# Filler matmuls around the first projection tiles of each later sublayer, to keep the tensor engine busy through the norm hand-over

A Trainium2 kernel in raw Bass, reviewed for correctness before it was run.

## The reference

~~~python
import math
import jax, jax.numpy as jnp
from jax import lax
import numpy as np
D_MODEL = 1024
BATCH = 1
SEQ = 256
DEPTH = 2
N_META = 16
D_FF = 2816
NORM_EPS = 1e-6
RET_HEADS = 4
RET_DK = 128
RET_DV = 128
RET_CHUNK = 128
GDN_HEADS = 4
GDN_DK = 128
GDN_DV = 128
GDN_CONV = 4
GDN_CHUNK = 64
GDN_QKV = 2 * GDN_HEADS * GDN_DK + GDN_HEADS * GDN_DV
SWA_HEADS = 8
SWA_KV_HEADS = 2
SWA_DH = 64
SWA_WINDOW = 128
SB_HEADS = 8
SB_DH = 64
ATT_BLOCK = 128
AB_WIDTHS = (RET_HEADS * RET_DK, RET_HEADS * RET_DK, RET_HEADS * RET_DV, RET_HEADS * RET_DV,
             GDN_QKV, GDN_HEADS * GDN_DV, GDN_HEADS, GDN_HEADS)
AB_IN = 2 * RET_HEADS * RET_DK + 2 * RET_HEADS * RET_DV + GDN_QKV + GDN_HEADS * GDN_DV + 2 * GDN_HEADS
AB_OUT = RET_HEADS * RET_DV + GDN_HEADS * GDN_DV
CD_WIDTHS = (SWA_HEADS * SWA_DH, SWA_KV_HEADS * SWA_DH, SWA_KV_HEADS * SWA_DH,
             SB_HEADS * SB_DH, SB_HEADS * SB_DH, SB_HEADS * SB_DH)
CD_IN = SWA_HEADS * SWA_DH + 2 * SWA_KV_HEADS * SWA_DH + 3 * SB_HEADS * SB_DH
CD_OUT = SWA_HEADS * SWA_DH + SB_HEADS * SB_DH
kernel_name = "hybrid_retention_gdn_swa_stickbreak_macaron"
def rms_norm(x, g):
    xf = x.astype(jnp.float32)
    y = xf * lax.rsqrt(jnp.mean(xf * xf, axis=-1, keepdims=True) + NORM_EPS)
    return (y * g.astype(jnp.float32)).astype(x.dtype)
def l2_normalize(x):
    return x * lax.rsqrt(jnp.sum(x * x, axis=-1, keepdims=True) + NORM_EPS)
def swiglu(x, w_gate, w_up, w_down):
    return (jax.nn.silu(x @ w_gate) * (x @ w_up)) @ w_down
def split_cols(t, widths):
    return jnp.split(t, np.cumsum(widths)[:-1].tolist(), axis=-1)
def pad_front(t, n):
    return jnp.pad(t, [(0, 0), (n, 0)] + [(0, 0)] * (t.ndim - 2))
def rotate_pairs(x, pos):
    d = x.shape[-1]
    inv_freq = 1.0 / (10000.0 ** jnp.linspace(0.0, 1.0, d // 2, dtype=jnp.float32))
    ang = pos[:, None] * inv_freq[None, :]
    cos = jnp.cos(ang)[None, :, None, :]
    sin = jnp.sin(ang)[None, :, None, :]
    x1, x2 = x[..., 0::2], x[..., 1::2]
    return jnp.stack([x1 * cos - x2 * sin, x2 * cos + x1 * sin], axis=-1).reshape(x.shape)
def causal_depthwise_conv(x, w):
    K, ch = w.shape
    return lax.conv_general_dilated(x, w[:, None, :], window_strides=(1,), padding=[(K - 1, 0)],
                                    dimension_numbers=('NWC', 'WIO', 'NWC'), feature_group_count=ch)
def retention_chunked(q, k, v):
    B, Lp, H, dk = q.shape
    dv = v.shape[-1]
    C = RET_CHUNK
    N = Lp // C
    q = q.reshape(B, N, C, H, dk)
    k = k.reshape(B, N, C, H, dk)
    v = v.reshape(B, N, C, H, dv)
    log_gamma = jnp.log1p(-jnp.exp2(-5.0 - jnp.arange(H, dtype=jnp.float32)))
    idx = jnp.arange(C, dtype=jnp.float32)
    diff = idx[:, None] - idx[None, :]
    intra_decay = jnp.where(diff >= 0, jnp.exp(jnp.maximum(diff, 0.0) * log_gamma[:, None, None]), 0.0)
    scores = jnp.einsum('bnihd,bnjhd->bnhij', q, k) * intra_decay
    intra = jnp.einsum('bnhij,bnjhe->bnihe', scores, v)
    zeta = jnp.exp((C - 1.0 - idx)[:, None] * log_gamma[None, :])
    xi = jnp.exp((idx + 1.0)[:, None] * log_gamma[None, :])
    kv = jnp.einsum('bnjhd,bnjhe->bnhde', k * zeta[..., None], v)
    chunk_decay = jnp.exp(C * log_gamma)[:, None, None]
    def step(S, kv_n):
        return S * chunk_decay + kv_n, S
    _, s_prev = lax.scan(step, jnp.zeros_like(kv[:, 0]), jnp.moveaxis(kv, 1, 0))
    s_prev = jnp.moveaxis(s_prev, 0, 1)
    cross = jnp.einsum('bnihd,bnhde->bnihe', q * xi[..., None], s_prev)
    return (intra + cross).reshape(B, Lp, H, dv)
def gated_delta_chunked(q, k, v, g, beta):
    B, Lp, H, dk = q.shape
    dv = v.shape[-1]
    C = GDN_CHUNK
    N = Lp // C
    def chunks(t):
        return jnp.moveaxis(t.reshape((B, N, C, H) + t.shape[3:]), 2, 3)
    q = chunks(q) * dk ** -0.5
    k = chunks(k)
    v = chunks(v)
    g = chunks(g)
    beta = chunks(beta)
    g_cum = jnp.cumsum(g, axis=-1)
    idx = jnp.arange(C)
    incl = idx[:, None] >= idx[None, :]
    strict = idx[:, None] > idx[None, :]
    gdiff = g_cum[..., :, None] - g_cum[..., None, :]
    decay = jnp.where(incl, jnp.exp(jnp.where(incl, gdiff, 0.0)), 0.0)
    k_beta = k * beta[..., None]
    a_mat = jnp.where(strict, jnp.einsum('bnhid,bnhjd->bnhij', k_beta, k) * decay, 0.0)
    system = a_mat + jnp.eye(C, dtype=a_mat.dtype)
    rhs = jnp.concatenate([v * beta[..., None], k_beta * jnp.exp(g_cum)[..., None]], axis=-1)
    sol = lax.linalg.triangular_solve(system, rhs, left_side=True, lower=True, unit_diagonal=True)
    u_vec, w_vec = sol[..., :dv], sol[..., dv:]
    qk = jnp.where(incl, jnp.einsum('bnhid,bnhjd->bnhij', q, k) * decay, 0.0)
    q_dec = q * jnp.exp(g_cum)[..., None]
    g_last = g_cum[..., -1]
    k_tail = k * jnp.exp(g_last[..., None] - g_cum)[..., None]
    def step(S, xs):
        u_n, w_n, qk_n, qd_n, kt_n, gl_n = xs
        v_new = u_n - jnp.einsum('bhcd,bhde->bhce', w_n, S)
        o_n = jnp.einsum('bhcd,bhde->bhce', qd_n, S) + jnp.einsum('bhij,bhje->bhie', qk_n, v_new)
        S = S * jnp.exp(gl_n)[..., None, None] + jnp.einsum('bhcd,bhce->bhde', kt_n, v_new)
        return S, o_n
    xs = tuple(jnp.moveaxis(t, 1, 0) for t in (u_vec, w_vec, qk, q_dec, k_tail, g_last))
    _, o = lax.scan(step, jnp.zeros((B, H, dk, dv), q.dtype), xs)
    return jnp.moveaxis(o, 0, 1).transpose(0, 1, 3, 2, 4).reshape(B, Lp, H, dv)
def swa_sink_attention(q, k, v, sinks):
    B, Lp, HQ, dh = q.shape
    HKV = k.shape[2]
    G = HQ // HKV
    BLK = ATT_BLOCK
    NB = Lp // BLK
    pad = BLK - N_META
    qb = q.reshape(B, NB, BLK, HKV, G, dh) * dh ** -0.5
    kb = k.reshape(B, NB, BLK, HKV, dh)
    vb = v.reshape(B, NB, BLK, HKV, dh)
    shift = ((0, 0), (1, 0), (0, 0), (0, 0), (0, 0))
    k_prev = jnp.pad(kb, shift)[:, :-1]
    v_prev = jnp.pad(vb, shift)[:, :-1]
    meta_k = jnp.broadcast_to(k[:, None, pad:BLK], (B, NB, N_META, HKV, dh))
    meta_v = jnp.broadcast_to(v[:, None, pad:BLK], (B, NB, N_META, HKV, dh))
    keys = jnp.concatenate([meta_k, k_prev, kb], axis=2)
    vals = jnp.concatenate([meta_v, v_prev, vb], axis=2)
    blocks = jnp.arange(NB)
    qpos = blocks[:, None] * BLK + jnp.arange(BLK)[None, :]
    kpos = (blocks[:, None] - 1) * BLK + jnp.arange(2 * BLK)[None, :]
    dpos = qpos[:, :, None] - kpos[:, None, :]
    band = (dpos >= 0) & (dpos < SWA_WINDOW) & (kpos[:, None, :] >= BLK)
    meta_vis = (pad + jnp.arange(N_META))[None, None, :] <= qpos[:, :, None]
    mask = jnp.concatenate([jnp.broadcast_to(meta_vis, (NB, BLK, N_META)), band], axis=-1)
    s = jnp.einsum('bnqhgd,bnkhd->bnhgqk', qb, keys)
    s = jnp.where(mask[None, :, None, None], s, -jnp.inf)
    sink = jnp.broadcast_to(sinks.astype(s.dtype).reshape(1, 1, HKV, G, 1, 1), s.shape[:-1] + (1,))
    p = jax.nn.softmax(jnp.concatenate([s, sink], axis=-1), axis=-1)[..., :-1]
    o = jnp.einsum('bnhgqk,bnkhd->bnqhgd', p, vals)
    return o.reshape(B, Lp, HQ, dh)
def stick_breaking_attention(q, k, v):
    B, Lp, H, dh = q.shape
    BLK = ATT_BLOCK
    NB = Lp // BLK
    pad = BLK - N_META
    kpos = jnp.arange(Lp)
    qb = jnp.moveaxis(q.reshape(B, NB, BLK, H, dh), 1, 0)
    scale = dh ** -0.5
    def block(args):
        q_blk, n = args
        qpos = n * BLK + jnp.arange(BLK)
        valid = (kpos[None, :] < qpos[:, None]) & (kpos[None, :] >= pad)
        z = jnp.einsum('bqhd,bkhd->bhqk', q_blk, k) * scale
        log_beta = jax.nn.log_sigmoid(z)
        log_1m_beta = jnp.where(valid, jax.nn.log_sigmoid(-z), 0.0)
        log_stick = lax.cumsum(log_1m_beta, axis=3, reverse=True) - log_1m_beta
        a = jnp.where(valid, jnp.exp(log_beta + log_stick), 0.0)
        return jnp.einsum('bhqk,bkhd->bqhd', a, v)
    o = lax.map(block, (qb, jnp.arange(NB)))
    return jnp.moveaxis(o, 0, 1).reshape(B, Lp, H, dh)
def mixer_ab(u, w_in, conv_w, a_log, dt_bias, out_norm, w_out):
    B, L, _ = u.shape
    f32 = jnp.float32
    rq, rk, rv, rg, gqkv, gz, gb, ga = split_cols(u @ w_in, AB_WIDTHS)
    pos = jnp.arange(L, dtype=f32)
    rq = rotate_pairs(rq.astype(f32).reshape(B, L, RET_HEADS, RET_DK), pos)
    rk = rotate_pairs(rk.astype(f32).reshape(B, L, RET_HEADS, RET_DK), pos) * RET_DK ** -0.5
    rv = rv.astype(f32).reshape(B, L, RET_HEADS, RET_DV)
    rpad = RET_CHUNK - N_META
    ret = retention_chunked(pad_front(rq, rpad), pad_front(rk, rpad), pad_front(rv, rpad))[:, rpad:]
    mu = jnp.mean(ret, axis=-1, keepdims=True)
    var = jnp.mean(jnp.square(ret - mu), axis=-1, keepdims=True)
    ret = ((ret - mu) * lax.rsqrt(var + NORM_EPS)).reshape(B, L, -1) * jax.nn.silu(rg.astype(f32))
    qkv = jax.nn.silu(causal_depthwise_conv(gqkv.astype(f32), conv_w.astype(f32)))
    gq, gk, gv = split_cols(qkv, (GDN_HEADS * GDN_DK, GDN_HEADS * GDN_DK, GDN_HEADS * GDN_DV))
    gq = l2_normalize(gq.reshape(B, L, GDN_HEADS, GDN_DK))
    gk = l2_normalize(gk.reshape(B, L, GDN_HEADS, GDN_DK))
    gv = gv.reshape(B, L, GDN_HEADS, GDN_DV)
    beta = jax.nn.sigmoid(gb.astype(f32))
    g = -jnp.exp(a_log.astype(f32)) * jax.nn.softplus(ga.astype(f32) + dt_bias.astype(f32))
    gpad = GDN_CHUNK - N_META
    o = gated_delta_chunked(*(pad_front(t, gpad) for t in (gq, gk, gv, g, beta)))[:, gpad:]
    o = rms_norm(o, out_norm) * jax.nn.silu(gz.astype(f32).reshape(B, L, GDN_HEADS, GDN_DV))
    mixed = jnp.concatenate([ret, o.reshape(B, L, -1)], axis=-1).astype(u.dtype)
    return mixed @ w_out
def mixer_cd(u, w_in, sinks, w_out):
    B, L, _ = u.shape
    pad = ATT_BLOCK - N_META
    Lp = L + pad
    cq, ck, cv, sq, sk, sv = [pad_front(t.astype(jnp.float32), pad) for t in split_cols(u @ w_in, CD_WIDTHS)]
    swa = swa_sink_attention(cq.reshape(B, Lp, SWA_HEADS, SWA_DH), ck.reshape(B, Lp, SWA_KV_HEADS, SWA_DH),
                             cv.reshape(B, Lp, SWA_KV_HEADS, SWA_DH), sinks)
    sb = stick_breaking_attention(sq.reshape(B, Lp, SB_HEADS, SB_DH), sk.reshape(B, Lp, SB_HEADS, SB_DH),
                                  sv.reshape(B, Lp, SB_HEADS, SB_DH))
    mixed = jnp.concatenate([swa.reshape(B, Lp, -1), sb.reshape(B, Lp, -1)], axis=-1)[:, pad:]
    return mixed.astype(u.dtype) @ w_out
def setup_inputs(seed: int = 0) -> dict:
    key = jax.random.key(seed)
    ks = jax.random.split(key, 16)
    f32 = jnp.float32
    n_even = (DEPTH + 1) // 2
    n_odd = DEPTH // 2
    def dense(k, shape, fan_in):
        return jax.random.normal(k, shape, f32) * fan_in ** -0.5
    x = jax.random.normal(ks[0], (BATCH, SEQ, D_MODEL), f32)
    meta_tokens = jax.random.normal(ks[1], (N_META, D_MODEL), f32)
    norm_gains = 1.0 + 0.01 * jax.random.normal(ks[2], (DEPTH, 6, D_MODEL), f32)
    ffn_w_gate = dense(ks[3], (DEPTH, 2, D_MODEL, D_FF), D_MODEL)
    ffn_w_up = dense(ks[4], (DEPTH, 2, D_MODEL, D_FF), D_MODEL)
    ffn_w_down = dense(ks[5], (DEPTH, 2, D_FF, D_MODEL), D_FF)
    ab_w_in = dense(ks[6], (n_even, D_MODEL, AB_IN), D_MODEL)
    ab_conv_w = dense(ks[7], (n_even, GDN_CONV, GDN_QKV), GDN_CONV)
    ab_a_log = jnp.log(jax.random.uniform(ks[8], (n_even, GDN_HEADS), f32, 1.0, 16.0))
    dt = jnp.exp(jax.random.uniform(ks[9], (n_even, GDN_HEADS), f32, math.log(1e-3), math.log(1e-1)))
    ab_dt_bias = dt + jnp.log(-jnp.expm1(-dt))
    ab_out_norm = 1.0 + 0.01 * jax.random.normal(ks[10], (n_even, GDN_DV), f32)
    ab_w_out = dense(ks[11], (n_even, AB_OUT, D_MODEL), AB_OUT)
    cd_w_in = dense(ks[12], (n_odd, D_MODEL, CD_IN), D_MODEL)
    cd_sinks = jax.random.normal(ks[13], (n_odd, SWA_HEADS), f32)
    cd_w_out = dense(ks[14], (n_odd, CD_OUT, D_MODEL), CD_OUT)
    return {"x": x, "meta_tokens": meta_tokens, "norm_gains": norm_gains,
            "ffn_w_gate": ffn_w_gate, "ffn_w_up": ffn_w_up, "ffn_w_down": ffn_w_down,
            "ab_w_in": ab_w_in, "ab_conv_w": ab_conv_w, "ab_a_log": ab_a_log, "ab_dt_bias": ab_dt_bias,
            "ab_out_norm": ab_out_norm, "ab_w_out": ab_w_out,
            "cd_w_in": cd_w_in, "cd_sinks": cd_sinks, "cd_w_out": cd_w_out}
def reference(x, meta_tokens, norm_gains, ffn_w_gate, ffn_w_up, ffn_w_down,
              ab_w_in, ab_conv_w, ab_a_log, ab_dt_bias, ab_out_norm, ab_w_out,
              cd_w_in, cd_sinks, cd_w_out):
    B = x.shape[0]
    meta = jnp.broadcast_to(meta_tokens[None].astype(x.dtype), (B, N_META, D_MODEL))
    h = jnp.concatenate([meta, x], axis=1)
    for i in range(DEPTH):
        g = norm_gains[i]
        j = i // 2
        y = swiglu(rms_norm(h, g[0]), ffn_w_gate[i, 0], ffn_w_up[i, 0], ffn_w_down[i, 0])
        h = h + 0.5 * rms_norm(y, g[1])
        u = rms_norm(h, g[2])
        if i % 2 == 0:
            y = mixer_ab(u, ab_w_in[j], ab_conv_w[j], ab_a_log[j], ab_dt_bias[j], ab_out_norm[j], ab_w_out[j])
        else:
            y = mixer_cd(u, cd_w_in[j], cd_sinks[j], cd_w_out[j])
        h = h + rms_norm(y, g[3])
        y = swiglu(rms_norm(h, g[4]), ffn_w_gate[i, 1], ffn_w_up[i, 1], ffn_w_down[i, 1])
        h = h + 0.5 * rms_norm(y, g[5])
    return h[:, N_META:]
_drawn_inputs = setup_inputs
def setup_inputs(seed=0):
    import zlib
    import numpy as np
    out = dict(_drawn_inputs(seed))
    spreads = {}
    factors = {'ab_out_norm': 8.0, 'cd_sinks': 8.0}
    for name, (base, spread) in spreads.items():
        noise = np.random.default_rng([zlib.crc32(name.encode()), seed]).standard_normal(out[name].shape)
        drawn = base * np.exp(spread * noise) if base else spread * noise
        out[name] = __import__('jax').numpy.asarray(drawn.astype(out[name].dtype))
    for name, factor in factors.items():
        out[name] = (out[name] * factor).astype(out[name].dtype)
    return out
~~~

## The kernel before

This version passed the check below.

Parts that the change does not touch are left out, as marked.

~~~python
from contextlib import ExitStack
import concourse.bass as bass
from concourse import mybir
import numpy as np
F32 = mybir.dt.float32
F32R = mybir.dt.float32r
ALU = mybir.AluOpType
ACT = mybir.ActivationFunctionType
AX = mybir.AxisListType
P = 128
N_META = 16
SEQ = 256
T = N_META + SEQ
D = 1024
KD = D // P
FF = 2816
KF = FF // P
EPS = 1e-6
CB = 256
KH = KF // 2
RAW = KH * CB
NRAW = 4
NW = 2
NPAIR = FF // CB
NBLK = D // CB
BANK = 512
LN_HALF = float(np.log(0.5))
LN_QSCALE = float(-0.5 * np.log(128.0))
EXP_SET = "natural_log_exp_and_others"
SILU_SET = "silu_and_others"
AB_IN = 4104
CD_IN = 2304
AB_CHUNKS = AB_IN // CB
CD_CHUNKS = CD_IN // CB
SUBLAYERS = [("ffn", 0), ("ab", 0), ("ffn", 0), ("ffn", 1), ("cd", 1), ("ffn", 1)]
SIZES = {"ffn": 2 * NPAIR + 2 * NBLK, "ab": AB_CHUNKS + NBLK, "cd": CD_CHUNKS + NBLK}
HR = HG = 4
TAIL = 32
TP = 2 * P + TAIL
N_MASKS = 8
UPPER, UPPER32, LOWER, LOWER32, DIAG16, MERGE = 0, 1, 2, 3, 4, 5
TOK = [(0, P), (P, P), (2 * P, T - 2 * P)]
AB_FIRST = {"rq": 0, "rk": 512, "rv": 1024, "rg": 1536, "gq": 2048, "gk": 2560, "gv": 3072, "gz": 3584}
AB_ROLE = [("rq", 0), ("rq", 1), ("rk", 0), ("rk", 1), ("rv", 0), ("rv", 1), ("gk", 0), ("rg", 0),
           ("gk", 1), ("rg", 1), ("gq", 0), ("gz", 0), ("gq", 1), ("gz", 1), ("gv", 0), ("gv", 1)]
AB_CONV = [n for n, (what, _) in enumerate(AB_ROLE) if what in ("gq", "gk", "gv")]
AB_GATES = [n for n, (what, _) in enumerate(AB_ROLE) if what in ("rg", "gz")]
AB_ROT, AB_V = range(0, 4), range(4, 6)
HS, DH = 8, 64
WINDOW = 128
NEG = -1e30
SB_TILES = [(0, 0), (P, P), (T - P, 2 * P)]
SBW = sum(T - q0 for _, q0 in SB_TILES)
CD_ORDER = [3, 5, 4, 6, 2, 0, 1, 7, 8]
# ... lines 55 to 85 left out
class Steps:
# ... lines 87 to 92 left out
    def enter(self, i, steps):
        self.loop, self.until = i * steps, self.n + steps
    def leave(self, steps, count):
        assert self.n == self.until
        self.n += steps * (count - 1)
        self.loop = 0
def build(nc, a, c, out):
# ... lines 100 to 110 left out
    def sem(name):
        return ctx.enter_context(nc.semaphore(name))
    with ctx:
# ... lines 114 to 122 left out
        rstd = sb("rstd", [2, T])
        ident = sb("ident", [P])
        ones = sb("ones", [P])
        gains = sb("gains", [12 * KD])
        masks = sb("masks", [N_MASKS, P])
# ... lines 128 to 179 left out
        PP = sb("PP", [2, 9, P])
        XX = sb("XX", [2, 9, P])
        R = sb("R", [9, P])
        ktail = sb("ktail", [8, P])
        vnew = sb("vnew", [HG, P])
        S = sb("S", [HG, P])
# ... lines 186 to 189 left out
        O = gv[:, :, :].rearrange("p h t -> p (h t)").rearrange("p (n c) -> p n c", c=P)
# ... lines 191 to 211 left out
        ps = ctx.enter_context(nc.psum_tensor("ps", [P, 8, BANK], F32))
# ... lines 213 to 344 left out
        UNITS = 4
# ... lines 346 to 355 left out
        GROUPS = ((0, 4), (4, 8), (8, 9))
        def blocks(bank, lo_, hi_):
            return ps[:, bank, 0:(hi_ - lo_) * P].rearrange("p (n c) -> p n c", c=P)
        def over(col, shape):
            return col.unsqueeze(2).to_broadcast(shape)
        def mask(n, count):
            return masks[:, n:n + 1, :].to_broadcast([P, count, P])
        subs, n, f = [], 0, 0
        for kind, layer in SUBLAYERS:
            subs.append((kind, n, layer, f))
            n += SIZES[kind]
            f += kind == "ffn"
        n_chunks = n
        def rows(n):
            for kind, b, _, _ in subs:
                if b <= n < b + SIZES[kind]:
                    return KH if kind == "ffn" and n - b >= 2 * NPAIR else KD
        def gain(layer, s, m):
            g = (layer * 6 + s) * KD + m
# ... lines 375 to 377 left out
        def sum_bank(kind):
            return {"ffn": 1, "ab": 6, "cd": 7}[kind]
        def tokens(k):
            return slice(N_META if k == len(subs) - 1 else 0, T)
        def out_tokens(k):
            return slice(N_META if k >= len(subs) - 2 else 0, T)
        def rstd_two(slot, tok=slice(0, T)):
            return rstd[:, slot:slot + 1, tok].to_broadcast([P, 2, tok.stop - tok.start])
        def two(b, tok=slice(0, T)):
            return ps[:, b:b + 2, tok]
        def pair_banks(j):
            return 4 - 4 * (j % 2)
        ffn_tokens = [tokens(k) for k, (kind, _, _, _) in enumerate(subs) if kind == "ffn"]
        def block_at(kind, i):
            return {"ffn": (0, 1, 2, 3), "ab": (2, 3, 0, 1), "cd": (0, 2, 1, 3)}[kind][i]
        XB = 2
        @block.sync
        def _(sp):
            sp.dma_start(ident[:, :], c["c_ident"]).then_inc(s_const, 16)
            sp.dma_start(x_tok[:, 0, :], a["x"][0, 0:P, :]).then_inc(s_in, 16)
            sp.dma_start(x_tok[:, 1, :], a["x"][0, P:2 * P, :]).then_inc(s_in, 16)
# ... lines 399 to 401 left out
            def load(n, src, i=0):
                sp.wait_ge(s_lo, n + 1 + i * NRAW)
                dst = raw[:, n % NRAW, 0:rows(n) * CB].rearrange("p (k c) -> p k c", c=CB)
                sp.dma_start(dst, src).then_inc(s_raw[n % NRAW], 16)
            for k, (kind, b, layer, f) in enumerate(subs):
                if kind == "ffn":
                    wg = a["ffn_w_gate"][layer, f % 2].rearrange("(k p) c -> p k c", p=P)
# ... lines 409 to 425 left out
                    for blk in range(NBLK):
                        for half in range(2):
                            load(b + 2 * NPAIR + 2 * blk + half,
                                 wd[:, half * KH:(half + 1) * KH, blk * CB:(blk + 1) * CB])
                if kind == "ab":
                    w_in = a["ab_w_in"][0].rearrange("(k p) c -> p k c", p=P)
                    w_out = a["ab_w_out"][0].rearrange("(k p) c -> p k c", p=P)
# ... lines 433 to 440 left out
                    for i in range(NBLK):
                        c0 = block_at("ab", i) * CB
                        load(b + AB_CHUNKS + i, w_out[:, :, c0:c0 + CB])
                if kind == "cd":
# ... lines 445 to 467 left out
        def _(pool):
            step = Steps(pool, s_pool)
            pool.memset(ones[:, :], 1.0).then_inc(s_ones, 1)
            def scale_y(k):
                pool.wait_ge(s_rstd, 2 * k)
                for g in (2, 3):
                    m, tok = slice(2 * g, 2 * g + 2), out_tokens(k - 1)
                    pool.tensor_tensor(yT[:, m, tok], yT[:, m, tok], rstd_two(0, tok), ALU.mult).then_inc(s_yr, 1)
            for k, (kind, b, _, _) in enumerate(subs):
                if k:
                    scale_y(k)
# ... lines 479 to 486 left out
                pool.tensor_tensor(h_sq[:, 0, 0, :], h_sq[:, 0, 0, :], h_sq[:, 0, 1, :], ALU.add).then_inc(s_hadd, 1)
                if kind == "ab":
                    pool.wait_ge(s_used, NW + b + 1)
                    pool.wait_ge(s_hsum, k + 1)
# ... lines 491 to 507 left out
                if kind == "cd":
# ... lines 509 to 512 left out
                    for x in range(2):
                        pool.wait_ge(s_ae, x + 1)
                        pool.tensor_tensor(zs[x][:, :, :], zs[x][:, :, :],
                                           before[:, :].unsqueeze(1).to_broadcast([P, 4, SBW]), ALU.mult).then_inc(s_am, 1)
            scale_y(len(subs))
        @block.scalar
        def _(act):
# ... lines 520 to 536 left out
            def y_block(k, i, n):
                q, layer, blk = NBLK * k + i, subs[k][2], block_at(subs[k][0], i)
                if q >= 2:
                    act.wait_ge(s_ss, q - 1)
# ... lines 541 to 551 left out
                for m in range(2 * blk + last, 2 * blk + 2):
                    act.activation(yT[:, m, tok], ps[:, m, tok], ACT.Copy, scale=gain(layer, norm_of(k) + 1, m))
            def inverse_root(slot, bank, log_scale, tok=slice(0, T)):
                step.done(act.activation(lnv[:, tok], ps[:, bank, tok], ACT.Ln, bias=EPS, scale=1.0 / D))
                act.activation(rstd[:, slot, tok], lnv[:, tok], ACT.Exp, bias=log_scale, scale=-0.5).then_inc(s_rstd, 1)
            def post_norm(k, kind):
# ... lines 558 to 569 left out
            def split_hi(half):
                act.wait_ge(s_m32, half + 1)
                if half == 0:
                    act.wait_ge(s_used, NW + subs[1][1] + AB_CHUNKS)
                m = slice(4 * (half % 2), 4 * (half % 2) + 4)
                act.activation(u_hi[:, m, :], yT[:, m, :], ACT.Copy).then_inc(s_mhi, 1)
            def out_projection(k, b):
                for blk in range(NBLK):
                    hi(b + blk + 2) if blk < 3 else None
                    y_block(k, blk, b + blk)
            def ab(k, b):
                act.preload_act_table_set(SILU_SET)
                to = {"rg": rg, "gz": gz, "gq": gq, "gk": gk, "gv": gv}
                def l2_square(v, x, m, count):
                    act.wait_ge(s_csilu, (1, 2, 4)[v])
                    act.activation(l2sq[:, 0:count, :], x[:, m:m + count, 0:T], ACT.Square).then_inc(s_l2sq, 1)
                def l2_root(v, count):
                    act.wait_ge(s_l2sum, v + 1)
                    if v:
                        act.wait_ge(s_l2, v)
                    o = ps[:, 0:4, 0:T] if v == 2 else ps[:, 4:6, 0:T]
                    step.done(act.activation(l2r[:, 0:count, :], o, ACT.Ln, bias=EPS))
                    act.activation(l2r[:, 0:count, :], l2r[:, 0:count, :], ACT.Exp, scale=-0.5,
                                   bias=LN_QSCALE if v == 2 else 0.0).then_inc(s_l2r, 1)
                for st in range(AB_CHUNKS + 2):
# ... lines 595 to 764 left out
            act.wait_ge(s_gains, 1)
            for k, (kind, b, layer, f) in enumerate(subs):
                hi(b + 1)
                pre_norm(k, kind, layer, b)
                if kind == "ffn":
# ... lines 770 to 788 left out
                    y_block(k, NBLK - 1, b + SIZES[kind] - 1)
                elif kind == "ab":
                    ab(k, b)
                else:
                    cd(k, b)
# ... lines 794 to 798 left out
        def _(dve):
# ... lines 800 to 803 left out
            def lo(n, i=0):
                if n >= n_chunks:
                    return
                if n in [b + 2 for _, b, _, _ in subs]:
                    dve.wait_ge(s_lo, NRAW + n)
                dve.wait_ge(s_hi, n + 1 + i * 4)
# ... lines 810 to 855 left out
            def make_input(k, kind, layer):
                if k:
                    dve.wait_ge(s_rstd, 2 * k)
                for g in range(KD // 2 + 1):
                    if k and g < KD // 2:
                        update_h(k, g)
                    if g and k < len(subs):
                        input_lo(k, layer, g - 1)
            def split_lo(half):
# ... lines 865 to 871 left out
            def conv(n):
                q, (what, half) = AB_CONV.index(n), AB_ROLE[n]
                if q:
                    dve.wait_ge(s_conv, q)
                dve.wait_ge(s_used, NW + subs[1][1] + n + 1)
                dve.tensor_tensor(qraw[:, :, :], two(2 * (n % 2)), rstd_two(1), ALU.mult).then_inc(s_cx, 1)
                own = n == AB_CONV[-1]
# ... lines 879 to 883 left out
                for d in range(0 if own else 1, 4):
                    for m in range(2):
# ... lines 886 to 888 left out
                        ins = dve.scalar_tensor_tensor(acc[:, d:T], src[:, 0:T - d], w, acc[:, d:T], ALU.mult, ALU.add) \
                            if d else dve.tensor_scalar(acc, src[:, 0:T], w, None, ALU.mult)
                        if d == 3 and m == 1:
                            ins.then_inc(s_conv, 1)
                        elif m == 1:
                            step.done(ins)
            def ab(k, b):
                sm = [small[:, n, :].rearrange("p (t h) -> p t h", h=HG) for n in range(8)]
                def l2_norm(v, x, m, count):
                    dve.wait_ge(s_l2r, v + 1)
                    dve.tensor_tensor(x[:, m:m + count, 0:T], x[:, m:m + count, 0:T], l2r[:, 0:count, :], ALU.mult)\
                        .then_inc(s_l2, 1)
                for st in range(AB_CHUNKS + 1):
# ... lines 902 to 935 left out
                    if st == 1:
                        dve.wait_ge(s_const, 16 * 8)
                        for m in range(KD):
                            ins = dve.tensor_scalar(w_ba[:, m, :], w_ba[:, m, :], gain(subs[k][2], norm_of(k), m), None,
                                                    ALU.mult)
                        ins.then_inc(s_wba, 1)
# ... lines 942 to 962 left out
                    n = st - 1
                    if 0 <= n < AB_CHUNKS and n not in AB_CONV:
                        what, m = AB_ROLE[n]
                        dst = qraw[:, :, :] if n in AB_ROT else {"rv": rv, "rg": rg, "gz": gz}[what][:, 2 * m:2 * m + 2, :]
# ... lines 967 to 1006 left out
                for g, (lo_, hi_) in enumerate(GROUPS):
# ... lines 1008 to 1010 left out
                    dve.tensor_tensor(XX[:, 1, lo_:hi_, :], PP[:, 1, lo_:hi_, :],
                                      ident[:, :].unsqueeze(1).to_broadcast([P, n, P]), ALU.add).then_inc(s_X0, 1)
                dve.wait_ge(s_kk, 2)
                for g, (lo_, hi_) in enumerate(GROUPS):
# ... lines 1015 to 1025 left out
                for r in range(1, 4):
                    if r == 3:
                        for g, (lo_, hi_) in enumerate(GROUPS):
                            dve.wait_ge(s_P, 6 + g + 1)
                            dve.tensor_tensor(XX[:, 0, lo_:hi_, :], PP[:, 0, lo_:hi_, :],
                                              ident[:, :].unsqueeze(1).to_broadcast([P, hi_ - lo_, P]), ALU.add)\
                                .then_inc(s_IP, 1)
                    for g, (lo_, hi_) in enumerate(GROUPS):
                        dve.wait_ge(s_round, 3 * r + g + 1)
                        src = [blocks(4 * g + 2 + z, lo_, hi_) if g < 2 else
                               ps[:, 6 if r < 3 else 0, z * P:(z + 1) * P].unsqueeze(1) for z in range(2)]
                        if r == 3 and g < 2:
                            dve.tensor_copy(XX[:, 0, lo_:hi_, :], src[0])
                        dve.tensor_tensor(XX[:, 1, lo_:hi_, :], XX[:, 1, lo_:hi_, :], src[1], ALU.add).then_inc(s_X, 1)
# ... lines 1040 to 1083 left out
            def cd(k, b):
# ... lines 1085 to 1122 left out
                for st in range(1, CD_CHUNKS + 1):
# ... lines 1124 to 1128 left out
                    dve.wait_ge(s_used, NW + b + st)
                    bank = 2 * ((st - 1) % 2)
                    if c_ == 2:
                        for head in range(2):
                            src = slice(head * DH, (head + 1) * DH)
                            for half in range(2):
                                dve.tensor_tensor(kdup[half * DH:(half + 1) * DH, head, :], ps[src, bank, 0:T],
                                                  rstd[src, 1, :], ALU.mult)
                        ins = dve.tensor_tensor(cv[:, :], ps[:, bank + 1, 0:T], rstd[:, 1, :], ALU.mult)
                    else:
                        to, m = (cq, c_) if c_ < 2 else ((sbq, sbk, sbv)[(c_ - 3) // 2], (c_ - 3) % 2)
                        ins = dve.tensor_tensor(to[:, 2 * m:2 * m + 2, 0:T], two(bank), rstd_two(1), ALU.mult)
                    ins.then_inc(s_cdc, 1)
                    if st == 4:
# ... lines 1143 to 1155 left out
                for u in range(UNITS):
                    if u + 1 < UNITS:
                        window_max(u + 1)
                    window_norm(u)
                split_lo(2)
                split_lo(3)
                out_projection(k, b + CD_CHUNKS)
            dve.wait_ge(s_gT, 1)
            dve.tensor_copy(gains[:, :], ps[:, 0, 0:12 * KD]).then_inc(s_gains, 1)
            dve.wait_ge(s_cwT, 1)
            dve.tensor_copy(convw[:, :], ps[:, 1, 0:4 * 12]).then_inc(s_cwc, 1)
            dve.wait_ge(s_gains, 1)
            for g in range(2):
                dve.wait_ge(s_xT, 3 * g + 3)
                for t, (n, c0) in ((0, (P, N_META)), (2, (N_META, 0))):
                    src = ps[:, XB + 2 * t + g, 0:4 * n].rearrange("p (m t) -> p m t", m=4)
                    if t:
                        dve.wait_ge(s_xc, g + 1)
                    ins = dve.tensor_copy(hT[:, 4 * g:4 * g + 4, c0:c0 + n], src)
                ins.then_inc(s_h, 2)
            lo(0)
            for k, (kind, b, layer, f) in enumerate(subs):
                make_input(k, kind, layer)
                if kind == "ffn":
                    lo(b + 2)
                    dve.wait_ge(s_rstd, 2 * k + 1)
                    scale_gate(b, f, 0)
                    with dve.Fori(0, (NPAIR - 3) // 2) as i:
                        step.enter(i, 2)
                        for s in (1, 2):
                            lo(b + 2 * s + 1, i)
                            product(b, f, s - 1, i)
                            lo(b + 2 * s + 2, i)
                            scale_gate(b, f, s, i)
                            hidden_lo(f, s - 1, i)
                    step.leave(2, (NPAIR - 3) // 2)
                    for s in range(NPAIR - 2, NPAIR + NBLK):
                        if s == NPAIR:
                            product(b, f, s - 1)
                        lo(b + 2 * s + 1)
                        if s < NPAIR:
                            product(b, f, s - 1)
                        if s > NPAIR:
                            add_squares(k, s - NPAIR - 1)
                        if s == NPAIR:
                            hidden_lo(f, s - 1)
                        lo(b + 2 * s + 2)
                        if s < NPAIR:
                            scale_gate(b, f, s)
                            hidden_lo(f, s - 1)
                    add_squares(k, NBLK - 1)
                elif kind == "ab":
                    ab(k, b)
                else:
                    cd(k, b)
            make_input(len(subs), "none", 0)
            for g in range(2):
                dve.wait_ge(s_oT, 2 * g + 2)
                dve.tensor_copy(o_tok[:, 1, g * BANK:(g + 1) * BANK], ps[:, 4 + g, :]).then_inc(s_oc, 1)
        @block.tensor
        def _(pe):
            pe.sem_inc(s_used, NW)
            def tiles(n, bank, rhs_hi, rhs_lo, i=0, first=True, last=True, final=False, between=None,
                      tok=slice(0, T)):
                pe.wait_ge(s_lo, NRAW + n + 1 + i * 4)
                for m in range(2):
                    for kk in range(rows(n)):
                        w = slice(kk * CB + m * P, kk * CB + m * P + P)
                        wh, wl = w_hi[:, n % NW, w], w_lo[:, n % NW, w]
                        o = ps[:, bank + m, tok]
                        pe.matmul(o, wh, rhs_hi[:, kk, tok], start=first and kk == 0, stop=False)
                        pe.matmul(o, wh, rhs_lo[:, kk, tok], start=False, stop=False)
                        ins = pe.matmul(o, wl, rhs_hi[:, kk, tok], start=False, stop=last and kk == rows(n) - 1)
                    if final and m == 0:
                        ins.then_inc(s_ytile, 1)
                    if between and m == 0:
                        between()
                ins.then_inc(s_used, 1)
            def first_tiles(k, n, bank):
                pe.wait_ge(s_lo, NRAW + n + 1)
                for g in range(KD // 2 + 1):
                    for lo_pass, g_ in ((False, g), (True, g - 1)):
                        if not 0 <= g_ < KD // 2:
                            continue
                        for kk in (2 * g_, 2 * g_ + 1):
                            pe.wait_ge(s_ulo if lo_pass else s_uhi, KD * k + kk + 1)
                            for m in range(2):
                                w = slice(kk * CB + m * P, kk * CB + m * P + P)
                                wh, wl = w_hi[:, n % NW, w], w_lo[:, n % NW, w]
                                tok = tokens(k)
                                o = ps[:, bank + m, tok]
                                if lo_pass:
                                    ins = pe.matmul(o, wh, u_lo[:, kk, tok], start=False, stop=kk == KD - 1,
                                                    skip_group_check=True)
                                else:
                                    pe.matmul(o, wh, u_hi[:, kk, tok], start=kk == 0, stop=False, skip_group_check=True)
                                    pe.matmul(o, wl, u_hi[:, kk, tok], start=False, stop=False, skip_group_check=True)
                ins.then_inc(s_used, 1)
            def pair(b, f, j, i=0):
                pe.wait_ge(s_prod, NPAIR * f + j + 1 + i * 2)
                tiles(b + 2 * j, pair_banks(j), u_hi, u_lo, i, tok=ffn_tokens[f])
                tiles(b + 2 * j + 1, pair_banks(j) + 2, u_hi, u_lo, i, tok=ffn_tokens[f])
            def pre_norm_sum(k, kind):
                o = ps[:, sum_bank(kind), 0:T]
                pe.wait_ge(s_hadd, k + 1)
                pe.matmul(o, ones[:, :], h_sq[:, 0, 0, :], start=True, stop=True).then_inc(s_hsum, 1)
            def post_norm_sum(k):
                pe.wait_ge(s_ss, NBLK * (k + 1))
                tok = out_tokens(k)
                pe.matmul(ps[:, 0, tok], ones[:, :], ss[:, tok], start=True, stop=True).then_inc(s_ysum, 1)
            def half_tile(n, bank, m, half, tok=slice(0, T)):
                for kk in range(4 * half, 4 * half + 4):
                    w = slice(kk * CB + m * P, kk * CB + m * P + P)
                    wh, wl = w_hi[:, n % NW, w], w_lo[:, n % NW, w]
                    for w_, u_ in ((wh, u_hi), (wh, u_lo), (wl, u_hi)):
                        ins = pe.matmul(ps[:, bank + m, tok], w_, u_[:, kk, tok], start=kk == 0 and w_ is wh and u_ is u_hi,
                                        stop=kk == KD - 1 and w_ is wl, skip_group_check=True)
                return ins
            def mm(o, lhsT, rhs, start=True, stop=True):
                return pe.matmul(o, lhsT, rhs, start=start, stop=stop, skip_group_check=True)
            def ab(k, b):
                def feat(x, q):
                    return x[:, q % 4, q // 4 * P:(q // 4 + 1) * P]
                def tails(bank, c0, x, rhs):
                    for h in range(HG):
                        ins = mm(ps[h * TAIL:(h + 1) * TAIL, bank, c0:c0 + P], x[:, h, 2 * P:TP], rhs(h))
                    return ins
                def l2_sum(v, count):
                    pe.wait_ge(s_l2sq, v + 1)
                    for m in range(count):
                        ins = mm(ps[:, m if v == 2 else 4 + m, 0:T], ones[:, :], l2sq[:, m, :])
                    ins.then_inc(s_l2sum, 1)
                for n in range(AB_CHUNKS):
                    if n >= 2:
                        if n - 2 in AB_CONV:
                            pe.wait_ge(s_cx, AB_CONV.index(n - 2) + 1)
                        else:
                            pe.wait_ge(s_evac, n - 1 - sum(x < n - 2 for x in AB_CONV))
                    if n == 0:
                        first_tiles(k, b, 0)
                    else:
                        tiles(b + n, 2 * (n % 2), u_hi, u_lo,
                              between=(lambda: pre_norm_sum(k, "ab")) if n == 1 else None)
                    if n == 1:
                        pe.wait_ge(s_wba, 1)
                        pe.wait_ge(s_rstd, 2 * k + 1)
                        for t, (c0, w) in enumerate(TOK):
                            for h in range(HG if t == 2 else 1):
                                h_ = slice(h * TAIL, h * TAIL + w)
                                for kk in range(KD):
                                    mm(ps[h_, 7, 9 * t:9 * t + 8], hT[:, kk, c0:c0 + w], w_ba[:, kk, :],
                                       kk == 0, kk == KD - 1)
                                ins = mm(ps[h_, 7, 9 * t + 8:9 * t + 9], rstd[:, 1, c0:c0 + w], ident[:, 0:1])
                        ins.then_inc(s_ba, 1)
                    if n - 1 in AB_ROT:
                        pe.wait_ge(s_evac, n)
                        if n > 1:
                            pe.wait_ge(s_rot, n - 1)
                        for m in range(2):
                            ins = mm(ps[:, 4 + m, 0:T], swap[:, :], qraw[:, m, :])
                        ins.then_inc(s_swap, 1)
                    if n == 5:
                        pe.wait_ge(s_rot, 4)
                        pe.wait_ge(s_bac, 1)
                        off = 0
                        for t, (c0, w) in enumerate(TOK):
                            for h in range(HR):
                                ins = mm(ps[0:w, 4 + h, off:off + T - c0], rk[:, h, c0:c0 + w], rq[:, h, c0:T])
                            off += T - c0
                        ins.then_inc(s_score, 1)
                    if n == 6:
                        pe.wait_ge(s_attn, 1)
                        pe.wait_ge(s_evac, 6)
                        for t, (c0, w) in enumerate(TOK):
                            for h in range(HR):
                                ins = pe.transpose(ps[0:w, 4 + t, h * P:(h + 1) * P], rv[:, h, c0:c0 + w], ident[:, :])
                            ins.then_inc(s_rvT, 1)
                    if n == 7:
                        pe.wait_ge(s_rvc, 3)
                        for h in range(HR):
                            off = 0
                            for t, (c0, w) in enumerate(TOK):
                                ins = mm(ps[:, 4 + h, c0:T], rv_tok[0:w, t, h * P:(h + 1) * P],
                                         attn[0:w, h, off:off + T - c0], t == 0, t == 2)
                                off += T - c0
                        ins.then_inc(s_pv, 1)
                    if n == 8:
                        pe.wait_ge(s_ret, 1)
                        for h in range(HR):
                            ins = mm(ps[:, 4 + h, 0:T], ones[:, :], ret[:, h, :])
                        ins.then_inc(s_mean, 1)
                    if n == 9:
                        pe.wait_ge(s_rsq, 1)
                        for h in range(HR):
                            ins = mm(ps[:, 4 + h, 0:T], ones[:, :], attn[:, h, 0:T])
                        ins.then_inc(s_var, 1)
                    if n == 10:
# ... lines 1353 to 1369 left out
                for q in range(8):
                    ins = pe.transpose(ps[:, q // 4, q % 4 * P:(q % 4 + 1) * P], feat(gk, q), ident[:, :])
                ins.then_inc(s_kT, 1)
                for q in range(8):
# ... lines 1374 to 1379 left out
                for q in range(9):
                    ins = pe.transpose(ps[:, 4 + q // 4, q % 4 * P:(q % 4 + 1) * P], dN[:, q, :], ident[:, :])
                ins.then_inc(s_AT, 1)
                pe.wait_ge(s_csilu, 6)
                pe.wait_ge(s_l2r, 3)
                for q in range(8):
                    pe.transpose(ps[:, q // 4, q % 4 * P:(q % 4 + 1) * P], feat(gv, q), ident[:, :])
                tails(7, P, gv, lambda h: ident[:, :])
                pe.wait_ge(s_l2, 3)
                for q in range(8):
                    mm(ps[:, 2 + q // 4, q % 4 * P:(q % 4 + 1) * P], feat(gk, q), feat(gq, q))
                tails(7, 0, gk, lambda h: gq[:, :, 2 * P:TP]).then_inc(s_kk, 1)
                for r in range(4):
                    for g, (lo_, hi_) in enumerate(GROUPS):
# ... lines 1394 to 1404 left out
                        for q in range(lo_, hi_):
# ... lines 1406 to 1413 left out
                            if r:
                                ins = mm(o(3), p_, xt)
                        if r == 3 and g < 2:
                            pe.wait_ge(s_IP, g + 1)
                            pe.wait_ge(s_P, 9)
# ... lines 1419 to 1441 left out
                def retention_half(i, m):
                    pe.wait_ge(s_lo, NRAW + b + AB_CHUNKS + i + 1)
                    pe.wait_ge(s_mlo, 1)
                    half_tile(b + AB_CHUNKS + i, 2 * block_at("ab", i), m, 0)
                for t, (lo_, hi_) in enumerate(GROUPS):
                    if t:
# ... lines 1448 to 1465 left out
                    for q in range(lo_, hi_):
                        o = ps[:, 2, (q - lo_) * P:(q - lo_ + 1) * P]
                        if t == 1:
                            mm(o, feat(gq, q), S[:, q - 4, :], True, False)
                        ins = mm(o, dT[:, q, :], vnew[:, q - lo_, :], t == 0, True)
                    if t < 2:
                        for q in range(lo_, hi_):
# ... lines 1473 to 1477 left out
                for q in range(9):
                    ins = pe.transpose(ps[:, (0, 1, 3)[q // 4], q % 4 * P:(q % 4 + 1) * P], O[:, q, :], ident[:, :])
                ins.then_inc(s_ot, 1)
                n = b + AB_CHUNKS
                pe.wait_ge(s_mlo, 2)
                for i in range(2):
                    for m in range(2):
                        ins = half_tile(n + i, 2 * block_at("ab", i), m, 1)
                    ins.then_inc(s_used, 1)
                for i in (2, 3):
                    tiles(n + i, 2 * block_at("ab", i), u_hi, u_lo, final=i == 3)
            def cd(k, b):
                def half(s):
# ... lines 1491 to 1501 left out
                def stick_sums(x):
                    pe.wait_ge(s_lm, x + 1)
                    pe.wait_ge(s_aw, 1) if x else pe.wait_ge(s_zc, 2)
                    for h in range(4):
                        for j, (k0, q0) in enumerate(SB_TILES):
                            for i in range(j, 3):
                                q1 = SB_TILES[i][1]
                                ins = mm(ps[:, 4 + h, offs[j] + q1 - q0:offs[j] + T - q0],
                                         masks[:, LOWER, :] if i == j else ones[:, :],
                                         lm[x][:, h, offs[i]:offs[i] + T - q1], i == j, i == 2)
                    ins.then_inc(s_cum, 1)
# ... lines 1513 to 1552 left out
                for t, (c0, n) in enumerate(TOK):
                    pe.transpose(ps[0:n, 4, t * P:(t + 1) * P], cv[:, c0:c0 + n], ident[:, :])
                for t, (k0, _) in enumerate(SB_TILES):
                    for m in range(4):
                        ins = pe.transpose(ps[:, 5 + t, m * P:(m + 1) * P], sbv[:, m, k0:k0 + P], ident[:, :])
                ins.then_inc(s_vT, 1)
                for u in range(UNITS):
# ... lines 1560 to 1564 left out
                    for m in range(n):
                        src = unit_probs(u)[:, m, :]
                        if u == 0:
                            ins = pe.transpose(ps[:, 4 + m // 4, m % 4 * P:(m % 4 + 1) * P], src, ident[:, :])
                        else:
                            for kt in range((keys + P - 1) // P):
                                w = min(P, keys - kt * P)
                                o = ps[0:w, 4 + kt, m * P:(m + 1) * P] if u < 3 else \
                                    ps[0:w, 4 + kt // 2, (2 * (kt % 2) + m) * P:(2 * (kt % 2) + m + 1) * P]
                                ins = pe.transpose(o, src[:, kt * P:kt * P + w], ident[:, :])
                    ins.then_inc(s_wt, 1)
                    if u == 1:
# ... lines 1577 to 1609 left out
            pe.wait_ge(s_in, 80)
            pe.transpose(ps[:, 0, 0:12 * KD], g_tok[:, :], ident[0:12 * KD, 0:12 * KD]).then_inc(s_gT, 1)
            pe.transpose(ps[:, 1, 0:4 * 12], cw_tok[:, :], ident[0:4 * 12, 0:4 * 12]).then_inc(s_cwT, 1)
            for g in range(2):
                for t, n in enumerate((P, P, N_META)):
                    for m in range(4):
                        src = x_tok[0:n, t, (4 * g + m) * P:(4 * g + m + 1) * P]
                        ins = pe.transpose(ps[:, XB + 2 * t + g, m * n:(m + 1) * n], src, ident[0:n, 0:n])
                    ins.then_inc(s_xT, 1)
            pe.wait_ge(s_ones, 1)
            pe.wait_ge(s_cwc, 1)
            pe.wait_ge(s_h, KD // 2)
            for k, (kind, b, layer, f) in enumerate(subs):
                if kind == "ffn":
                    pe.wait_ge(s_prod, NPAIR * f + 1)
# ... lines 1625 to 1633 left out
                    for blk in range(NBLK):
                        for half in range(2):
# ... lines 1636 to 1638 left out
                            tiles(b + 2 * NPAIR + 2 * blk + half, 2 * blk, hid_hi[:, h, :], hid_lo[:, h, :],
                                  first=half == 0, last=half == 1, final=blk == NBLK - 1 and half == 1, tok=tokens(k))
                elif kind == "ab":
                    ab(k, b)
                else:
                    cd(k, b)
                post_norm_sum(k)
            for g in range(2):
                for t in range(2):
                    pe.wait_ge(s_h, KD // 2 * len(subs) + 2 * g + 2)
                    for m in range(4):
                        src = hT[:, 4 * g + m, N_META + t * P:N_META + (t + 1) * P]
                        ins = pe.transpose(ps[:, 2 + 2 * t + g, m * P:(m + 1) * P], src, ident[:, :])
                    ins.then_inc(s_oT, 1)
INPUTS = ["x", "meta_tokens", "norm_gains", "ffn_w_gate", "ffn_w_up", "ffn_w_down", "ab_w_in", "ab_conv_w",
          "ab_a_log", "ab_dt_bias", "ab_out_norm", "ab_w_out", "cd_w_in", "cd_sinks", "cd_w_out"]
def kernel(**inputs):
# ... lines 1656 to 1660 left out
    aps = {name: nc.dram_tensor(name, v.shape, mybir.dt.from_np(v.dtype), kind="ExternalInput").ap()
           for name, v in arrays.items()}
    out = nc.dram_tensor("out", (1, SEQ, D), F32, kind="ExternalOutput").ap()
# ... lines 1664 to 1666 left out
~~~

## The change

Between two sublayers the tensor engine waits for the post-norm, the residual update and the new input, and its clock may fall back to half rate. The change adds `keep_clock`, which issues 16 matmuls of `ones` against `ident` into a PSUM bank that holds nothing live. It runs once before the first input block of sublayers 1 to 5 and once more after the first pair of feature blocks, so that the real projection matmuls start warm. The bank is chosen from the previous sublayer's output order, so that it has already been evacuated.

~~~diff
--- before.py
+++ after.py
@@ -1232,9 +1232,13 @@
                         between()
                 ins.then_inc(s_used, 1)
             def first_tiles(k, n, bank):
                 pe.wait_ge(s_lo, NRAW + n + 1)
+                if k:
+                    keep_clock(k, 16)
                 for g in range(KD // 2 + 1):
+                    if k and g == 1:
+                        keep_clock(k, 16)
                     for lo_pass, g_ in ((False, g), (True, g - 1)):
                         if not 0 <= g_ < KD // 2:
                             continue
                         for kk in (2 * g_, 2 * g_ + 1):
@@ -1262,8 +1266,12 @@
             def post_norm_sum(k):
                 pe.wait_ge(s_ss, NBLK * (k + 1))
                 tok = out_tokens(k)
                 pe.matmul(ps[:, 0, tok], ones[:, :], ss[:, tok], start=True, stop=True).then_inc(s_ysum, 1)
+            def keep_clock(k, count):
+                bank = 7 if subs[k - 1][0] == "ab" else 3
+                for _ in range(count):
+                    pe.matmul(ps[:, bank, 0:P], ones[:, :], ident[:, :], start=True, stop=True)
             def half_tile(n, bank, m, half, tok=slice(0, T)):
                 for kk in range(4 * half, 4 * half + 4):
                     w = slice(kk * CB + m * P, kk * CB + m * P + P)
                     wh, wl = w_hi[:, n % NW, w], w_lo[:, n % NW, w]
~~~

## The check

The check is the build for the chip, then a run in the instruction-level simulator with its race detector on. The run must end, and the outputs must be finite and agree with the reference within bounds. The ways it can end:

A. it passes
B. a data race: two accesses to the same memory (SBUF, PSUM or DRAM) that nothing orders, a PSUM bank conflict among them
C. a semaphore race: a wait that different increments can meet, or an increment or clear that is not ordered with a wait and can change what the wait sees
D. deadlock or hang: instructions wait on each other for ever, whether the build finds the cycle, the simulator stops, or the run times out
E. NaN or inf turns up in an output or on the way
F. wrong values: finite, but they differ from the reference by more than the check allows
G. a read of memory that was never written or still holds another tile's data, or an access out of bounds
H. the build refuses the kernel: no space, an operand or instruction that the hardware rules do not allow, or a check of the builder such as low-precision accumulation
I. the chip stops the program with an error

## The review, before the run

The new instructions run only on the tensor engine. They add no wait and no increment, so every semaphore count is unchanged and no new cycle of waits can form. What remains is whether the scratch bank is free, whether the operands are stable, and whether an open accumulation is disturbed.

**Scratch bank against the previous sublayer's readers.** This is the riskiest point. The first call comes before any `s_uhi` wait, so it runs earlier than any PSUM write of `first_tiles` did before. For every k an order comes from `post_norm_sum(k - 1)`, which waits `pe.wait_ge(s_ss, NBLK * (k + 1))`, that is 4k increments as seen from sublayer k. The fourth increment of a sublayer follows the squares of its last output block. The scalar engine's Copy of that last block, `act.activation(yT[:, m, tok], ps[:, m, tok], ACT.Copy, ...)`, stands at the end of `y_block` and may still be running. The last block's banks are therefore unsafe and the earlier ones are safe.

By `block_at`, the bank cases are:
- Previous ffn (k = 1, 3, 4): order 0,1,2,3. The last block is banks 6 and 7; bank 3 is in the second block. Scratch is 3, which is safe.
- Previous ab (k = 2): order 2,3,0,1. The last block is banks 2 and 3; bank 7 is in the second block. Scratch is 7, which is safe.
- Previous cd (k = 5): order 0,2,1,3. The last block is banks 6 and 7; bank 3 is in the third block. Scratch is 3, which is safe by one block.

The cd case relies on scalar-engine program order: the third block's Copy precedes the fourth block's square. The passing version already depends on the same distance. After ab, `post_norm_sum` writes bank 0, which belongs to the third block there, under the same `s_ss` wait.

**Scratch bank against the new sublayer.** Pre-norm sums use bank 1, 6 or 7 for ffn, ab or cd. The scratch banks for those are 3 or 7, 3, and 3, so none coincides. The post-norm sum is in bank 0. `first_tiles` accumulates in 0,1 for ab. The drain pattern of cd implies 0,1 and `pair_banks(0)` implies 4,5 for ffn, though those two calls are in omitted lines. None overlaps the scratch bank.

**Accumulation state.** The second call falls at `g == 1`, with two groups open in `bank` and `bank + 1`. The Trainium skill's PSUM page says a starting matmul clears written bits over its own 2 KiB bank only, so those partial sums survive. Later real use of the scratch bank begins with `start=first and kk == 0`: ab or cd tile 1 in banks 2,3, ffn tile `b + 1` in 6,7, or pair 1 in 0..3. That overwrites the filler within the columns it computes. For k = 5 the tokens start at 16, and columns 0..15 of the filler are not read by the final sublayer's token range.

**Group check.** The filler is start and stop in one instruction, on a bank whose last group is closed. Existing `tiles` calls already start there without `skip_group_check`, bank 7 after ab included.

**Operands.** `ones` is ordered by `pe.wait_ge(s_ones, 1)`. `ident` has already served the first transposes. Both are used as constants in the code shown, and both already feed matmuls. The shapes are 128×128 into `ps[:, bank, 0:P]`, 512 bytes per partition, within one bank. Every result is 1.0, so nothing non-finite arises.

**Repeated writes.** All 16 matmuls and the following real tile are on one in-order engine, so these writes stay in order among themselves.

**Python scope.** `keep_clock` is defined after `first_tiles` but before any call. `subs[k - 1]` is guarded by `if k`.

Least trust: the first `keep_clock` at k = 5, which is nearest to a pending read, together with the omitted middle of `y_block`. If an earlier block's Copy were deferred past the last square, it would race. The visible loop copies each block within its own call.

Chances: A 89%, B 5%, C 0.5%, D 1%, E 0.5%, F 1.5%, G 0.5%, H 1.5%, I 0.5%.

Forecast: A

## The result

The version passed the check. It also gave the right result on a Trainium2 chip.

## An earlier try

An earlier version of this change failed with a data race:

~~~text
PsumBankConflict: PSUM bank conflict (core 0): PE WRITE(ps) and the earlier Activation READ(ps) both use PSUM bank 3, partitions 0-31, and nothing orders them: the earlier instruction is Activation instruction #210 and engine PE is only synchronized with Activation instructions through #209. Two engines may not access one 2048-byte PSUM bank within the same 32-partition quadrant at the same time, reads included and whether or not their bytes overlap (here partitions 0-127 on Activation and 0-127 on PE): the bank is one single-ported RAM per partition and the hardware does not arbitrate. On trn2 the NEFF runs to completion and NRT reports TRAINIUM_NC_ERROR_TYPE_PSUM_COLLISION (NRT_EXEC_COMPLETED_WITH_ERR, code 1004), a colliding read can return corrupted data and a colliding Activation or DVE write is mostly dropped; measured for every pairing of a PE write, an Activation read or write and a DVE read or write in one block, clean across quadrants and across banks. Order the two with a semaphore wait, or put them on different banks. (neuron-cc's scheduler fences such pairs, in a pass concourse does not run; Tile serializes the accesses to each PSUM bank.)
[cut]
~~~

From that version to this one:

~~~diff
--- before.py
+++ after.py
@@ -1228,22 +1228,22 @@
                         ins = pe.matmul(o, wl, rhs_hi[:, kk, tok], start=False, stop=last and kk == rows(n) - 1)
                     if final and m == 0:
                         ins.then_inc(s_ytile, 1)
                     if between and m == 0:
                         between()
                 ins.then_inc(s_used, 1)
             def first_tiles(k, n, bank):
                 pe.wait_ge(s_lo, NRAW + n + 1)
                 if k:
-                    keep_clock(8)
+                    keep_clock(k, 16)
                 for g in range(KD // 2 + 1):
                     if k and g == 1:
-                        keep_clock(8)
+                        keep_clock(k, 16)
                     for lo_pass, g_ in ((False, g), (True, g - 1)):
                         if not 0 <= g_ < KD // 2:
                             continue
                         for kk in (2 * g_, 2 * g_ + 1):
                             pe.wait_ge(s_ulo if lo_pass else s_uhi, KD * k + kk + 1)
                             for m in range(2):
                                 w = slice(kk * CB + m * P, kk * CB + m * P + P)
                                 wh, wl = w_hi[:, n % NW, w], w_lo[:, n % NW, w]
                                 tok = tokens(k)
@@ -1261,21 +1261,22 @@
                 tiles(b + 2 * j + 1, pair_banks(j) + 2, u_hi, u_lo, i, tok=ffn_tokens[f])
             def pre_norm_sum(k, kind):
                 o = ps[:, sum_bank(kind), 0:T]
                 pe.wait_ge(s_hadd, k + 1)
                 pe.matmul(o, ones[:, :], h_sq[:, 0, 0, :], start=True, stop=True).then_inc(s_hsum, 1)
             def post_norm_sum(k):
                 pe.wait_ge(s_ss, NBLK * (k + 1))
                 tok = out_tokens(k)
                 pe.matmul(ps[:, 0, tok], ones[:, :], ss[:, tok], start=True, stop=True).then_inc(s_ysum, 1)
-            def keep_clock(count):
+            def keep_clock(k, count):
+                bank = 7 if subs[k - 1][0] == "ab" else 3
                 for _ in range(count):
-                    pe.matmul(ps[:, 3, 0:T], ones[:, :], ss[:, :], start=True, stop=True)
+                    pe.matmul(ps[:, bank, 0:P], ones[:, :], ident[:, :], start=True, stop=True)
             def half_tile(n, bank, m, half, tok=slice(0, T)):
                 for kk in range(4 * half, 4 * half + 4):
                     w = slice(kk * CB + m * P, kk * CB + m * P + P)
                     wh, wl = w_hi[:, n % NW, w], w_lo[:, n % NW, w]
                     for w_, u_ in ((wh, u_hi), (wh, u_lo), (wl, u_hi)):
                         ins = pe.matmul(ps[:, bank + m, tok], w_, u_[:, kk, tok], start=kk == 0 and w_ is wh and u_ is u_hi,
                                         stop=kk == KD - 1 and w_ is wl, skip_group_check=True)
                 return ins
             def mm(o, lhsT, rhs, start=True, stop=True):
~~~

## Which parts matter

Each of these was run through the same check:

- the change without its part at lines 1236 to 1237 (from `for g in range(KD // 2 + 1):`) of the kernel before: passed the check

## Why

**Scratch bank against the previous sublayer's drain.** The first filler in `first_tiles` stands before any wait on `s_uhi`. What holds it back from the scalar engine's PSUM reads is the preceding `post_norm_sum`, with `pe.wait_ge(s_ss, NBLK * (k + 1))`. That wait covers the last output block's squares. It does not cover the trailing `act.activation(yT[:, m, tok], ps[:, m, tok], ACT.Copy, ...)` of that block in `y_block`. Copies of earlier blocks precede those squares on the scalar engine, so they are covered.

`block_at` gives the order, and block n fills banks 2n and 2n+1:
- After an ffn (0,1,2,3) the last block is in banks 6 and 7, and bank 3 belongs to the second block.
- After ab (2,3,0,1) the last block is in banks 2 and 3, and bank 7 belongs to the second block.
- After cd (0,2,1,3) the last block is in banks 6 and 7, and bank 3 belongs to the third block.

`bank = 7 if subs[k - 1][0] == "ab" else 3` therefore never names a bank of the last block.

**What the earlier try decides.** It wrote `ps[:, 3, 0:T]` after every kind of sublayer. The detector reported a PE write against an Activation read of bank 3, with PE "only synchronized with Activation instructions through #209" and the reader at #210. One instruction short is what the trailing Copy would give. By `block_at`, bank 3 is in the last block only after ab, which points to the hand-over into k = 2. The message names no sublayer, so that placing is a deduction.

**Scratch bank against the new sublayer.** The fillers touch bank 3 or 7, while the first tiles accumulate elsewhere: banks 0 and 1 for ab, and, as those two calls are left out, 4 and 5 for ffn as `pair_banks(0)` implies and 0 and 1 for cd as its visible drain implies. `sum_bank` gives 1 for ffn, 6 for ab and 7 for cd. The cd sublayer follows an ffn, so its filler is in bank 3. A filler in bank 7 there would have shared the bank of the pre-norm sum.

**Open accumulation.** The second call comes after the first two feature blocks, with both groups of `first_tiles` open. The Trainium skill's page "PSUM — Partial Sum Buffer" says a starting matmul clears written bits only over its own bank and the quadrants it writes. A filler in `bank` or `bank + 1` would have cleared that bank's written bits and overwritten columns 0 to 127 of its open group, and the next partial product would have overwritten the sum in the remaining columns.

**After the filler.** The next real tile in the scratch bank is issued later on the same engine and starts with `start=first and kk == 0`. In the code shown, the 1.0 values are not added to anything.

**Operands.** `ones` and `ident` stay constant in the code shown, and the tensor engine waits for `s_ones` before the first sublayer. The earlier try streamed `ss`, which every sublayer rewrites. The change to `ident` removes that dependence, but no run shows that `ss` alone would have failed.

**Semaphores.** The fillers carry no wait and no increment, so all counts stay as they were.

**What the evidence does not settle.** The run with a part left out passed. Its part at lines 1236 to 1237 appears to cover both calls, so it shows little beyond the helper being harmless when unused. The new bank rule without the new operand was not run, nor the reverse. Several lines of `y_block` and of `add_squares` are left out.

## On a chip

This version did run on a Trainium2 chip and gave the right result, so correctness is not left open for that run. Whether the filler keeps the clock up is: the Trainium skill's page "TensorE: Matmul & The Clock Gate" puts the activity window near 3.4 µs and free-running, and no timing of this kernel is shown.

## The review in hindsight

The forecast was right. The deciding step was to ask what the tensor engine actually knows when the first filler issues. The review answered that `s_ss` covers the squares but that the last block's Copy "may still be running", then concluded: "The last block's banks are therefore unsafe and the earlier ones are safe." Applied to each order in `block_at`, this rules out banks 2 and 3 after ab, which includes the bank the earlier try used; it is wider than needed, since the last block's trailing loop starts at `2 * blk + last` and so copies only bank 3 there.

The review treated the step from the squares to the fourth `s_ss` increment as settled although those lines are left out. The earlier try's message, one Activation instruction short, fits it.

Its least-trusted place, the call at k = 5, was a reasonable choice among the hand-overs of this version, since bank 3 lies one block before the last there. The hand-over that the earlier try most likely failed at was k = 2, and the review closed it with the same argument.

No flaw that affects the choice of bank shows in the reasoning.

## What to carry to other kernels

When extra writes go into a PSUM bank thought to be idle, find the waits the writer has passed and list which reads and writes of that bank by other engines they cover; a semaphore raised after one read of a bank says nothing of a later read of the same bank. Where several phases drain their banks in different orders, work the choice out per predecessor, since one fixed bank can be free after one phase and still being read after another. Also keep such a write out of any bank with an open accumulation, because a starting matmul clears the written bits of its whole bank in the quadrants it writes.
